# A change to a kernel

A Trainium2 kernel in Tile for eight cores. Each change is traced through the code before it is run; then its result is given, and at the end why.

## The inputs

From the reference program:

~~~python
D_MODEL = 1024
BATCH = 1
SEQ = 1024
DEPTH = 2
N_EVEN = (DEPTH + 1) // 2
N_ODD = DEPTH // 2
CHUNK = 128
EPS = 1e-6
F32 = jnp.float32
RET_HEADS = 4
RET_DK = 256
RET_DV = 256
RET_QK = RET_HEADS * RET_DK
RET_V = RET_HEADS * RET_DV
ROPE_BASE = 10000.0
SSD_INNER = D_MODEL
SSD_HEADDIM = 64
SSD_HEADS = SSD_INNER // SSD_HEADDIM
SSD_GROUPS = 2
SSD_HPG = SSD_HEADS // SSD_GROUPS
SSD_STATE = 128
SSD_CONV = 4
SSD_CONV_CH = SSD_INNER + 2 * SSD_GROUPS * SSD_STATE
IN_SIZES = (RET_QK, RET_QK, RET_V, RET_V, SSD_INNER, SSD_CONV_CH, SSD_HEADS)
IN_PROJ = sum(IN_SIZES)
MIX_WIDTH = RET_V + SSD_INNER
S5_GROUP = 16
S5_GROUPS = D_MODEL // S5_GROUP
S5_STATE = 64
D_FF = 4 * D_MODEL
kernel_name = "hybrid_retention_ssd_s5_trunk"
~~~

The reference program's inputs, by name, type and shape, before any split over the cores:

~~~text
x: bfloat16 [1, 1024, 1024]
pre_mix_norm: bfloat16 [2, 1024]
post_mix_norm: bfloat16 [2, 1024]
pre_mlp_norm: bfloat16 [2, 1024]
post_mlp_norm: bfloat16 [2, 1024]
w_in: bfloat16 [1, 1024, 6672]
conv_w: bfloat16 [1, 4, 1536]
conv_b: bfloat16 [1, 1536]
dt_bias: bfloat16 [1, 16]
a_log: bfloat16 [1, 16]
d_ssd: bfloat16 [1, 16]
ssd_norm: bfloat16 [1, 1024]
w_out: bfloat16 [1, 2048, 1024]
lam_re: bfloat16 [1, 64, 64]
lam_im: bfloat16 [1, 64, 64]
log_step: bfloat16 [1, 64]
b_re: bfloat16 [1, 64, 64, 16]
b_im: bfloat16 [1, 64, 64, 16]
c_re: bfloat16 [1, 64, 16, 64]
c_im: bfloat16 [1, 64, 16, 64]
d_s5: bfloat16 [1, 1024]
w_glu_a: bfloat16 [1, 1024, 1024]
w_glu_b: bfloat16 [1, 1024, 1024]
w_up: bfloat16 [2, 1024, 4096]
w_down: bfloat16 [2, 4096, 1024]
~~~

## The kernel

This version passes the check below. Parts that the changes do not touch are left out, as marked.

~~~python
import math
from contextlib import ExitStack
import numpy as np
import concourse.bass as bass
import concourse.tile as tile
from concourse import mybir
from concourse.masks import make_identity
from concourse.libnrt import PhysicalAddress, get_dma_mask_from_physical
from concourse.kernels.custom_comms.operand import DstId, remote_transfer
from concourse.kernels.custom_comms.mesh import tile_mesh_alltoall_device, tile_mesh_allgather_device
BF = mybir.dt.bfloat16
F32 = mybir.dt.float32
I32 = mybir.dt.int32
ACT = mybir.ActivationFunctionType
ALU = mybir.AluOpType
CORES = ("core_a", "core_b", "hbm")
GROUPS = [list(range(8))]
EPS = 1e-6
TWO_PI = 2.0 * math.pi
MAGIC = 12582912.0
C1 = 6.28125
C2 = TWO_PI - 6.28125
def input_shard_spec():
    g = (None, CORES, None)
    return {
        "dt_bias": (None, "hbm"),
        "a_log": (None, "hbm"),
        "d_ssd": (None, "hbm"),
        "ssd_norm": (None, "hbm"),
        "w_up": (None, None, "hbm"),
        "w_down": (None, "hbm", None),
        "lam_re": g,
        "lam_im": g,
        "log_step": (None, CORES),
        "b_re": (None, CORES, None, None),
        "b_im": (None, CORES, None, None),
        "c_re": (None, CORES, None, None),
        "c_im": (None, CORES, None, None),
        "d_s5": (None, CORES),
    }
def _bf16_table():
    ang = np.arange(1024, dtype=np.float64)[:, None] * 10000.0 ** (-np.arange(128, dtype=np.float64) / 128)[None, :]
    cs = np.stack([np.cos(ang), np.sin(ang)], 0).reshape(2, 8, 128, 128).transpose(1, 3, 0, 2)
    out = np.zeros((8, 128, 640))
    for c in range(8):
        out[c, :, 0:512] = np.stack([cs[c], cs[c ^ 1]], 2).reshape(128, 512)
        half = c % 2
        block = [half * 4 + i for i in range(4)] + [8 + half, 10 + half]
        for i, b in enumerate(block):
            for t in range(4):
                out[c, 12 * t + b, 512 + 6 * t + i] = 1.0
            out[c, 48 + b, 512 + 24 + i] = 1.0
        for i in range(5):
            out[c, 60 + i, 512 + 30 + i] = 1.0
    return out
def _decay_columns():
    log_g = np.log1p(-(2.0 ** (-5.0 - np.arange(4, dtype=np.float64))))
    m = np.arange(128, dtype=np.float64)[:, None]
    gch = np.broadcast_to(np.exp(128.0 * log_g), (128, 4))
    out = []
    for core in range(8):
        half = core % 2
        halo = np.ones((128, 1))
        if core < 2:
            halo[3 * core:3 * core + 3] = 0.0
        lg = np.tile(log_g[2 * half:2 * half + 2], 2)
        xi = np.exp((m + 1.0) * lg)
        out.append(np.concatenate([np.exp((127.0 - m) * lg) / 16.0, np.exp(-(m + 1.0) * lg) / 16.0, xi, xi * xi, gch,
                                   halo], 1))
    return np.stack(out).astype(np.float32)
class PairLink:
    def __init__(self, tc, dsts, sends):
        self.tc, self.stack = tc, ExitStack()
        self.cc = self.stack.enter_context(tc.collective(replica_groups=GROUPS, shared_outs=dsts, sems=sends + 1))
        self.slots = list(self.cc.sems)
        self.passed = self.cc.remote_sem_update_broadcast(self.slots[sends]).ins
    def send(self, dst, src):
        cc, slot = self.cc, self.slots.pop(0)
        for arm in self.tc.SwitchCoreId([mybir.EngineType.Pool], n=128):
            ps = arm.pa.phys
            pa = PhysicalAddress.from_phys(ps ^ 1)
            cc.remote_dma_fused([remote_transfer(dst_ids=[DstId(rid=pa.rid, pnc=pa.pnc)],
                                                 dma_engine_mask=get_dma_mask_from_physical(ps, ps ^ 1),
                                                 remote_sem=slot.sem, src=src, dst=dst)])
        cc.wait_inc(slot, 16, acquire=[dst])
        if len(self.slots) == 1:
            cc.wait_inc(self.slots[0], self.passed.remote_sem_inc(), acquire=[dst])
            self.stack.close()
def kernel(tc, ins, outs):
    import ml_dtypes
    nc = tc.nc
    out = outs[0]
    bt_d = nc.inline_tensor(_bf16_table().astype(ml_dtypes.bfloat16), name="bf16_table")
    dc_d = nc.inline_tensor(_decay_columns(), name="decay_cols")
    x = ins["x"][0]
    V, S, G, PE = nc.vector, nc.scalar, nc.gpsimd, nc.tensor
    class Pinned:
        def __init__(self, engine):
            self.engine = engine
        def __getattr__(self, name):
            call = getattr(self.engine, name)
            return lambda *a, **k: tc.keep_in_program_order(call(*a, **k))
    def wait_for(ins, earlier):
        tc.add_manual_dep(ins.ins, earlier.ins.name,
                          mybir.DependencyInfo(mybir.DependencyClass.Sync, mybir.DependencyReason.DATA),
                          reason="leave the DMA queues to the exchange")
    with (
        tc.sbuf_pool(name="const", bufs=1) as cp,
        tc.sbuf_pool(name="work", bufs=1) as wp,
        tc.sbuf_pool(name="wring", bufs=8) as ring,
        tc.psum_pool(name="psum", bufs=5) as pp,
        tc.psum_pool(name="psacc", bufs=1) as pacc,
        tc.psum_pool(name="psaux", bufs=1) as paux,
    ):
        def ps_f32(name="mm"):
            return pp.tile([128, 512], F32, name=name, tag="mm")
        def ps_bf(name="tr"):
            return pp.tile([128, 1024], BF, name=name, tag="mm")
        def aux_f32():
            return paux.tile([128, 512], F32, name="aux", tag="aux")
        def aux_bf():
            return paux.tile([128, 1024], BF, name="auxb", tag="aux")
        pid = nc.sync.partition_id()
        half_ = pid % 2
        mate = pid // 2 * 2 + (pid + 1) % 2
        xa = wp.tile([128, 1024], BF, name="xa")
        xb = wp.tile([128, 1024], BF, name="xb", tag="X1")
        xh = wp.tile([6, 1024], BF, name="xh", tag="v")
        rows = cp.tile([33, 128], BF, name="rows")
        S.dma_start(out=rows[0:16, :], in_=ins["pre_mix_norm"].rearrange("d (k p) -> (d k) p", p=128))
        S.dma_start(out=rows[16:32, :], in_=ins["pre_mlp_norm"].rearrange("d (k p) -> (d k) p", p=128))
        S.dma_start(out=rows[32:33, :], in_=ins["d_s5"][:, :])
        crow = cp.tile([64, 128], BF, name="crow")
        S.dma_start(out=crow[0:48, :], in_=ins["conv_w"][0].rearrange("t (k p) -> (t k) p", p=128))
        S.dma_start(out=crow[48:60, :], in_=ins["conv_b"].rearrange("a (k p) -> (a k) p", p=128))
        S.dma_start(out=crow[60:64, :], in_=ins["ssd_norm"].rearrange("a (k p) -> (a k) p", p=128))
        nc.sync.dma_start(out=xa[:], in_=x[bass.ds(pid * 128, 128), :])
        nc.sync.dma_start(out=xb[:], in_=x[bass.ds(mate * 128, 128), :])
        nc.sync.dma_start(out=xh[0:3], in_=x[bass.ds((pid * 128 + 1021) % 1024, 3), :])
        nc.sync.dma_start(out=xh[3:6], in_=x[bass.ds((mate * 128 + 1021) % 1024, 3), :])
        dcol = cp.tile([128, 21], F32, name="dcol")
        nc.sync.dma_start(out=dcol[:], in_=dc_d[bass.ds(pid, 1), :, :].rearrange("a p c -> (a p) c"))
        win = ins["w_in"][0].rearrange("(k p) c -> p k c", p=128)
        wdt = cp.tile([128, 8, 8], BF, name="wdt")
        nc.sync.dma_start(out=wdt[:], in_=win[:, :, bass.ds(half_ * 8 + 6656, 8)])
        btab = cp.tile([128, 640], BF, name="btab")
        nc.sync.dma_start(out=btab[:], in_=bt_d[bass.ds(pid, 1), :, :].rearrange("a p c -> (a p) c"))
        rt = btab[:, 0:512].rearrange("p (c s r) -> p c s r", c=2, s=2)
        sel = btab[0:64, 512:640]
        hp = cp.tile([128, 3, 8], BF, name="hp")
        for i, nm in enumerate(("dt_bias", "a_log", "d_ssd")):
            G.dma_start(out=hp[:, i, :], in_=ins[nm][0].partition_broadcast(128))
        def wblock(src, k, n, behind=None):
            t = ring.tile([128, k, n], BF, name="w", tag="w")
            d = nc.sync.dma_start(out=t[:], in_=src)
            if behind is not None:
                wait_for(d, behind)
            return t
        def win_block(c0):
            return wblock(win[:, :, bass.ds(half_ * 512 + c0, 512)], 8, 512)
        w_x = win_block(5120)
        w_bc = ring.tile([128, 8, 2, 128], BF, name="w", tag="w")
        for i in range(2):
            nc.sync.dma_start(out=w_bc[:, :, i, :], in_=win[:, :, bass.ds(half_ * 128 + 6144 + 256 * i, 128)])
        w_k = win_block(1024)
        w_v = win_block(2048)
        w_q = win_block(0)
        w_z = win_block(4096)
        w_g = win_block(3072)
        lstep = cp.tile([128, 8], BF, name="lstep")
        b1 = cp.tile([128, 8, 16], BF, name="b1")
        b2 = cp.tile([128, 8, 16], BF, name="b2")
        bre = ins["b_re"][0].rearrange("g p c -> p g c")
        bim = ins["b_im"][0].rearrange("g p c -> p g c")
        cn1 = cp.tile([128, 128], BF, name="cn1")
        cn2 = cp.tile([128, 128], BF, name="cn2")
        cre = ins["c_re"][0].rearrange("g c p -> (g c) p")
        cim = ins["c_im"][0].rearrange("g c p -> (g c) p")
        wb = cp.tile([128, 4, 1024], BF, name="wb")
        def late_params(behind):
            def late(d):
                wait_for(d, behind)
            lam = wp.tile([16, 128], BF, name="lam")
            for half in range(2):
                sl = slice(64 * half, 64 * half + 64)
                late(nc.sync.dma_start(out=lam[0:8, sl], in_=ins["lam_re"][0]))
                late(nc.sync.dma_start(out=lam[8:16, sl], in_=ins["lam_im"][0]))
            late(nc.sync.dma_start(out=lstep[:], in_=ins["log_step"][0].partition_broadcast(128)))
            late(nc.sync.dma_start(out=b1[0:64], in_=bre))
            late(nc.sync.dma_start(out=b1[64:128], in_=bim))
            late(nc.sync.dma_start(out=b2[0:64], in_=bim))
            late(nc.sync.dma_start(out=b2[64:128], in_=bre))
            late(nc.sync.dma_start(out=cn1[:, 0:64], in_=cre))
            late(nc.sync.dma_start(out=cn1[:, 64:128], in_=cim))
            late(nc.sync.dma_start(out=cn2[:, 0:64], in_=cim))
            late(nc.sync.dma_start(out=cn2[:, 64:128], in_=cre))
            for i in range(2):
                late(nc.sync.dma_start(out=wb[:, 2 * i, :], in_=ins["post_mix_norm"][i].partition_broadcast(128)))
                late(nc.sync.dma_start(out=wb[:, 2 * i + 1, :], in_=ins["post_mlp_norm"][i].partition_broadcast(128)))
            return lam
        ident = cp.tile([128, 128], BF, name="ident")
        make_identity(nc, ident[:])
        tri = cp.tile([128, 128], BF, name="tri")
# ... lines 204 to 206 left out
        ones = cp.tile([128, 128], BF, name="ones")
        G.memset(ones[:], 1.0)
        one_col = cp.tile([128, 1], F32, name="one_col")
        G.memset(one_col[:], 1.0)
        bdmask = cp.tile([128, 128], BF, name="bdmask")
# ... lines 212 to 217 left out
        parm = cp.tile([128, 2], F32, name="parm")
        V.tensor_reduce(out=parm[:, 0:1], in_=bdmask[:].rearrange("p (q r c) -> p r q c", r=2, c=16)[:, 0],
                        axis=mybir.AxisListType.XY, op=ALU.max)
        V.tensor_reduce(out=parm[:, 1:2], in_=bdmask[:].rearrange("p (q r c) -> p r q c", r=2, c=16)[:, 1],
                        axis=mybir.AxisListType.XY, op=ALU.max)
        sgn = cp.tile([128, 1], F32, name="sgn")
        G.memset(sgn[0:64, :], -1.0)
# ... lines 225 to 227 left out
        cols = cp.tile([128, 33], F32, name="cols")
        V.tensor_copy(cols[:], cps[:, 0:33])
        G = Pinned(nc.gpsimd)
        mhalf = cp.tile([128, 4], F32, name="mhalf")
        G.memset(mhalf[:], -0.5)
        def rsqrt_eps(dst, src):
            V.tensor_scalar(out=dst, in0=src, scalar1=EPS, scalar2=None, op0=ALU.add)
            G.tensor_tensor(out=dst, in0=dst, in1=mhalf[0:dst.shape[0], 0:dst.shape[1]], op=ALU.pow)
        def to_channels(hb, col0, dst):
            for n in range(2):
                tp = ps_bf()
# ... lines 239 to 241 left out
                if n == 0:
                    V.tensor_tensor(out=dst[:, 0:4, :], in0=tp[:, 0:512].rearrange("p (k r) -> p k r", k=4),
                                    in1=cols[:, col0:col0 + 4].unsqueeze(2).to_broadcast([128, 4, 128]), op=ALU.mult)
                else:
                    for k in range(4):
                        last = S.activation(out=dst[:, 4 + k, :], in_=tp[:, k * 128:(k + 1) * 128], func=ACT.Copy,
                                     scale=cols[:, col0 + 4 + k:col0 + 5 + k])
            return last
        def pre_norm(hb, col0, dst, name, hn_tag):
            ssq = wp.tile([128, 2], F32, name=name + "_ssq")
            for n in range(2):
                junk = wp.tile([128, 512], BF, name="junkq")
                S.activation(out=junk[:], in_=hb[:, n * 512:(n + 1) * 512], func=ACT.Square, scale=1.0 / 32.0,
                             accum_out=ssq[:, n:n + 1])
            r = wp.tile([128, 1], F32, name=name + "_r")
            V.tensor_scalar(out=r[:], in0=ssq[:, 0:1], scalar1=ssq[:, 1:2], scalar2=EPS, op0=ALU.add, op1=ALU.add)
            G.tensor_tensor(out=r[:], in0=r[:], in1=mhalf[:, 0:1], op=ALU.pow)
            hn = wp.tile([128, 1024], BF, name="hn", tag=hn_tag)
            for n in range(2):
                sl = slice(n * 512, (n + 1) * 512)
                V.tensor_scalar(out=hn[:, sl], in0=hb[:, sl], scalar1=r[:], scalar2=None, op0=ALU.mult)
            return to_channels(hn[:], col0, dst)
        hT = wp.tile([128, 8, 2, 131], BF, name="hT")
        for s, xs_ in enumerate((xa, xb)):
            pre_norm(xs_[:], 0, hT[:, :, s, 3:131], f"n0{s}", ("hn", "hb")[s])
        junkh = wp.tile([6, 1024], BF, name="junkh", tag="junk")
        ssqh = wp.tile([6, 1], F32, name="ssqh")
        S.activation(out=junkh[:], in_=xh[:], func=ACT.Square, scale=1.0 / 32.0, accum_out=ssqh[:])
        rsqrt_eps(ssqh[:], ssqh[:])
        V.tensor_tensor(out=ssqh[:], in0=ssqh[:], in1=dcol[0:6, 20:21], op=ALU.mult)
        hnh = wp.tile([6, 1024], BF, name="hnh", tag="kr")
# ... lines 273 to 278 left out
        def hrow(k, s):
            return hT[:, k, s, 3:131]
# ... lines 281 to 284 left out
        dt = wp.tile([128, 16], F32, name="dt")
        aneg = wp.tile([128, 16], F32, name="aneg")
        sp1 = wp.tile([128, 16], F32, name="sp1")
        S.activation(out=aneg[:].rearrange("p (s h) -> p s h", s=2), in_=hp[:, 1:2, :].to_broadcast([128, 2, 8]),
                     func=ACT.Exp)
# ... lines 290 to 294 left out
        S.activation(out=sp1[:], in_=sp1[:], func=ACT.Exp)
        S.activation(out=sp1[:], in_=sp1[:], func=ACT.Ln, bias=one_col[:])
        V.scalar_tensor_tensor(out=dt[:], in0=dt[:], scalar=0.0, in1=sp1[:], op0=ALU.max, op1=ALU.add)
        dA = wp.tile([128, 16], F32, name="dA")
        V.scalar_tensor_tensor(out=dA[:], in0=dt[:], scalar=-1.0, in1=aneg[:], op0=ALU.mult, op1=ALU.mult)
        dAh = wp.tile([128, 2, 16], BF, name="dAh")
# ... lines 301 to 304 left out
        ccols = cp.tile([128, 34], F32, name="ccols")
        V.tensor_copy(ccols[:], ccp[:, 0:34])
        dconv = cp.tile([128, 4, 6, 128], BF, name="dconv")
# ... lines 308 to 312 left out
        PE = Pinned(nc.tensor)
        xbcT = wp.tile([128, 6, 2, 131], BF, name="xbcT")
        for i in range(6):
            p = ps_f32()
            for k in range(8):
                w = w_x[:, k, i * 128:(i + 1) * 128] if i < 4 else w_bc[:, k, i - 4, :]
                PE.matmul(p[:, 0:262], w, hT[:, k].rearrange("p s r -> p (s r)"), start=k == 0, stop=k == 7)
            S.copy(xbcT[:, i].rearrange("p s r -> p (s r)"), p[:, 0:262])
# ... lines 321 to 325 left out
        cs = wp.tile([128, 32], F32, name="cs")
        V.tensor_copy(cs[:], csp[:, 0:32])
        dst_ = wp.tile([128, 16], F32, name="dst_")
        V.tensor_tensor(out=dst_[:], in0=cs[:, 16:32], in1=cs[:, 0:16], op=ALU.subtract)
        S.activation(out=dst_[:], in_=dst_[:], func=ACT.Exp)
        V.tensor_tensor(out=dst_[:], in0=dst_[:], in1=dt[:], op=ALU.mult)
        ecs = wp.tile([128, 32], F32, name="ecs")
        S.activation(out=ecs[:], in_=cs[:], func=ACT.Exp)
        a1 = wp.tile([128, 8, 2, 80], BF, name="a1")
        tdec = wp.tile([128, 2, 2, 8], BF, name="tdec")
# ... lines 336 to 341 left out
        xsr = wp.tile([128, 2, 640], BF, name="xsr")
# ... lines 343 to 354 left out
        def per_head(ap):
            return ap.rearrange("p (s h) -> p s h", s=2).unsqueeze(3).to_broadcast([128, 2, 8, 64])
        X1 = wp.tile([128, 2, 8, 64], BF, name="X1", tag="X1")
        X2 = wp.tile([128, 2, 8, 64], BF, name="X2", tag="X2")
        X3 = wp.tile([128, 2, 8, 64], BF, name="X3", tag="X3")
# ... lines 360 to 366 left out
        r1 = wp.tile([128, 8, 2, 80], BF, name="r1")
        tile_mesh_alltoall_device(tc, r1[:].rearrange("p d s f -> p d (s f)"), a1[:].rearrange("p d s f -> p d (s f)"),
                                  replica_groups=GROUPS)
        def chunk(ap, t):
            i = 4 * (t // 2)
            return ap[:, i:i + 4:3] if t % 2 == 0 else ap[:, i + 1:i + 3]
        r1f = r1[:].rearrange("p d s f -> p (d s) f")
        r1d = wp.tile([128, 16, 8], F32, name="r1d")
        G.tensor_tensor(out=r1d[:], in0=r1f[:, :, 64:72], in1=r1f[:, :, 72:80], op=ALU.add)
        b1o = wp.tile([128, 16, 64], BF, name="b1o")
        tmp1 = wp.tile([128, 2, 64], F32, name="tmp1")
# ... lines 378 to 384 left out
        s1 = wp.tile([128, 8, 2, 64], BF, name="s1")
        tile_mesh_alltoall_device(tc, s1[:].rearrange("p d s f -> p d (s f)"),
                                  b1o[:].rearrange("p (d s) f -> p d (s f)", s=2), replica_groups=GROUPS)
        rcos = rt[:, 0].unsqueeze(2).to_broadcast([128, 2, 2, 128])
        rsin = rt[:, 1].unsqueeze(2).to_broadcast([128, 2, 2, 128])
        def rotary_T(w, name):
            o = wp.tile([128, 2, 4, 128], BF, name=name)
            pa, pb = ps_f32(), ps_f32()
            for half, pt in ((0, pa), (1, pb)):
                p4 = pt[:].rearrange("p (s h r) -> p s h r", s=2, h=2)
                for h in range(2):
                    c = h * 256 + half * 128
                    for k in range(8):
                        PE.matmul(p4[:, :, h, :], w[:, k, c:c + 128], hT[:, k, :, 3:131], start=k == 0, stop=k == 7)
            p1 = pa[:].rearrange("p (s h r) -> p s h r", s=2, h=2)
            p2 = pb[:].rearrange("p (s h r) -> p s h r", s=2, h=2)
            t = [wp.tile([128, 2, 2, 128], BF, name=f"rot{i}") for i in range(4)]
# ... lines 402 to 411 left out
        v = wp.tile([128, 2, 512], BF, name="v", tag="v")
# ... lines 413 to 417 left out
        kr = wp.tile([128, 4, 2, 128], BF, name="kr")
# ... lines 419 to 422 left out
        for h in range(4):
            if h % 2:
                S.activation(out=kr[:, h].rearrange("p a b -> p (a b)"), in_=tp[:, h * 256:(h + 1) * 256],
                             func=ACT.Copy, scale=dcol[:, h:h + 1])
            else:
                V.tensor_scalar(out=kr[:, h].rearrange("p a b -> p (a b)"), in0=tp[:, h * 256:(h + 1) * 256],
                                scalar1=dcol[:, h:h + 1], scalar2=None, op0=ALU.mult)
        a2 = wp.tile([128, 8, 2, 128], BF, name="a2")
        for h in range(4):
            s, hh = divmod(h, 2)
            p = ps_f32()
            for half in range(2):
                PE.matmul(p[:, half * 256:(half + 1) * 256], kr[:, h, half, :], v[:, s, hh * 256:(hh + 1) * 256],
                          start=True, stop=True)
            a2_done = (V.tensor_copy if h % 2 else S.copy)(
                a2[:, :, s, hh * 64:(hh + 1) * 64].rearrange("p d (a e) -> p d a e", a=2),
                p[:].rearrange("p (a d e) -> p d a e", a=2, d=8))
        r2 = wp.tile([128, 8, 2, 128], BF, name="r2")
        tile_mesh_alltoall_device(tc, r2[:].rearrange("p d s f -> p d (s f)"), a2[:].rearrange("p d s f -> p d (s f)"),
                                  replica_groups=GROUPS)
        w_o = [wblock(ins["w_out"][0][bass.ds(half_ * 512 + 1024 * i, 512), :].rearrange("(k p) c -> p k c", p=128),
                      4, 1024, behind=a2_done) for i in range(2)]
        gch = cp.tile([128, 4, 64], F32, name="gch")
        V.tensor_copy(gch[:], dcol[:, 16:20].unsqueeze(2).to_broadcast([128, 4, 64]))
        r2f = r2[:].rearrange("p d s f -> p (d s) f")
        b2o = wp.tile([128, 16, 128], BF, name="b2o", tag="a2")
        tmp2 = wp.tile([128, 2, 128], F32, name="tmp2")
# ... lines 450 to 455 left out
        s2 = wp.tile([128, 8, 2, 128], BF, name="s2")
        tile_mesh_alltoall_device(tc, s2[:].rearrange("p d s f -> p d (s f)"),
                                  b2o[:].rearrange("p (d s) f -> p d (s f)", s=2), replica_groups=GROUPS)
        rmask = cp.tile([128, 4, 128], BF, name="rmask")
        for h in range(4):
            V.tensor_scalar(out=rmask[:, h, :], in0=tri[:], scalar1=dcol[:, 4 + h:5 + h], scalar2=None, op0=ALU.mult)
        qT = rotary_T(w_q, "qT")
        bcT = wp.tile([128, 2, 2, 128], BF, name="bcT")
# ... lines 464 to 471 left out
        cbm = wp.tile([128, 2, 128], BF, name="cbm")
# ... lines 473 to 477 left out
        seg = wp.tile([128, 16, 128], F32, name="seg")
        Lm = wp.tile([128, 16, 128], BF, name="Lm")
# ... lines 480 to 497 left out
        sc = wp.tile([128, 4, 128], BF, name="sc")
        V.tensor_tensor(out=sc[:], in0=sp[:].rearrange("p (h r) -> p h r", h=4), in1=rmask[:], op=ALU.mult)
        Mm = wp.tile([128, 16, 128], BF, name="Mm")
# ... lines 501 to 505 left out
        zg = wp.tile([128, 2, 2, 512], BF, name="zg")
# ... lines 507 to 511 left out
        yT = wp.tile([128, 2, 8, 128], BF, name="yT", tag="yT")
        ys = wp.tile([128, 2, 512], F32, name="ys", tag="Lm")
        ysn = wp.tile([128, 2, 512], BF, name="ysn", tag="b1o")
        ssq2 = wp.tile([128, 2], F32, name="ssq2")
        s1v = s1[:].rearrange("p d s (h q) -> p s h d q", h=8)
        yr = wp.tile([128, 2, 512], BF, name="yr", tag="kr")
        st6 = wp.tile([128, 4, 6], F32, name="st6")
        mv = wp.tile([128, 4, 2], F32, name="mv")
        rr = wp.tile([128, 4], F32, name="rr")
        def ssd_mm(s):
            pd = ps_f32()
            PE.matmul(pd[:], ident[:], X3[:, s].rearrange("p h q -> p (h q)"),
                      start=True, stop=False, skip_group_check=True)
            for hh in range(8):
                PE.matmul(pd[:, hh * 64:(hh + 1) * 64], Mm[:, s * 8 + hh, :], X1[:, s, hh, :], start=False,
                          stop=hh == 7, skip_group_check=True)
            po = ps_f32()
            s1c = wp.tile([128, 8, 64], BF, name=f"s1c{s}")
            (V.tensor_copy if s else S.copy)(s1c[:].rearrange("p h (d q) -> p h d q", d=8), s1v[:, s])
            PE.matmul(po[:], bcT[:, 1, s, :], s1c[:].rearrange("p h q -> p (h q)"), start=True, stop=True)
            return po, pd
        def ssd_el(s):
# ... lines 534 to 539 left out
            junk = wp.tile([128, 512], BF, name="junkq")
# ... lines 541 to 545 left out
        def ssd_tr(s):
            tp = ps_bf()
            for k in range(4):
                PE.transpose(tp[:, k * 128:(k + 1) * 128], ysn[:, s, k * 128:(k + 1) * 128], ident[:])
            V.tensor_tensor(out=yT[:, s, 4:8, :], in0=tp[:, 0:512].rearrange("p (k r) -> p k r", k=4),
                            in1=ccols[:, 30:34].unsqueeze(2).to_broadcast([128, 4, 128]), op=ALU.mult)
        def ret_mm(s):
            p = ps_f32()
            hs = slice(2 * s, 2 * s + 2)
            for h in range(2):
                o = p[:, h * 256:(h + 1) * 256]
# ... lines 557 to 564 left out
        def ret_el(s):
            hs, p = slice(2 * s, 2 * s + 2), r_ps[s]
            V.tensor_tensor(out=rr[:, hs], in0=mv[:, hs, 1], in1=dcol[:, 12 + 2 * s:14 + 2 * s], op=ALU.mult)
            rsqrt_eps(rr[:, hs], rr[:, hs])
            V.tensor_tensor(out=rr[:, hs], in0=rr[:, hs], in1=dcol[:, 8 + 2 * s:10 + 2 * s], op=ALU.mult)
            for h in range(2):
                V.tensor_scalar(out=yr[:, s, h * 256:(h + 1) * 256], in0=p[:, h * 256:(h + 1) * 256],
                                scalar1=mv[:, 2 * s + h, 0:1], scalar2=rr[:, 2 * s + h:2 * s + h + 1],
                                op0=ALU.subtract, op1=ALU.mult)
            V.tensor_tensor(out=yr[:, s], in0=yr[:, s], in1=zg[:, 1, s], op=ALU.mult)
        def ret_tr(s):
            tp = ps_bf()
            for k in range(4):
                PE.transpose(tp[:, k * 128:(k + 1) * 128], yr[:, s, k * 128:(k + 1) * 128], ident[:])
            S.copy(yT[:, s, 0:4, :], tp[:, 0:512].rearrange("p (k r) -> p k r", k=4))
# ... lines 580 to 594 left out
        def ffn_load(layer, part, behind, blocks=range(4)):
            up = ins["w_up"][layer].rearrange("(k p) f -> p k f", p=128)
            dn = ins["w_down"][layer].rearrange("(k p) c -> p k c", p=128)
            if part == "up":
                return [wblock(up[:, :, n * 512:(n + 1) * 512], 8, 512, behind) for n in blocks]
            return [wblock(dn[:, n * 4:(n + 1) * 4, :], 4, 1024, behind) for n in blocks]
        s5 = {}
        def s5_tables():
            lp = aux_bf()
            PE.transpose(lp[:, 0:16], lam[:], ident[0:16, 0:16])
            lr = cp.tile([128, 8], F32, name="lr")
            li = cp.tile([128, 8], F32, name="li")
            V.tensor_scalar(out=lr[:], in0=lp[:, 0:8], scalar1=-1e-4, scalar2=None, op0=ALU.min)
            V.tensor_copy(li[:], lp[:, 8:16])
            delta = cp.tile([128, 8], F32, name="delta")
            S.activation(out=delta[:], in_=lstep[:], func=ACT.Exp)
            dr = cp.tile([128, 8], F32, name="dr")
            th = cp.tile([128, 8], F32, name="th")
            V.tensor_tensor(out=dr[:], in0=lr[:], in1=delta[:], op=ALU.mult)
            V.tensor_tensor(out=th[:], in0=li[:], in1=delta[:], op=ALU.mult)
            def reduce_angle(dst, src, shape, name):
                n = cp.tile(shape, F32, name=name)
                V.tensor_scalar(out=n[:], in0=src, scalar1=1.0 / TWO_PI, scalar2=MAGIC, op0=ALU.mult, op1=ALU.add)
                V.tensor_scalar(out=n[:], in0=n[:], scalar1=MAGIC, scalar2=None, op0=ALU.subtract)
                V.scalar_tensor_tensor(out=dst, in0=n[:], scalar=-C1, in1=src, op0=ALU.mult, op1=ALU.add)
                V.scalar_tensor_tensor(out=dst, in0=n[:], scalar=-C2, in1=dst, op0=ALU.mult, op1=ALU.add)
            reduce_angle(th[:], th[:], [128, 8], "rn0")
            turn = cp.tile([128, 8], F32, name="turn")
            V.tensor_scalar(out=turn[:], in0=th[:], scalar1=1.0 / TWO_PI, scalar2=None, op0=ALU.mult)
            itau = cp.tile([128, 9], F32, name="itau")
            G.iota(itau[:], pattern=[[1, 9]], base=0, channel_multiplier=0, allow_small_or_imprecise_dtypes=True)
            ij = cp.tile([128, 128], F32, name="ij")
            G.iota(ij[:], pattern=[[1, 128]], base=0, channel_multiplier=0, allow_small_or_imprecise_dtypes=True)
            pang = cp.tile([128, 9, 8], F32, name="pang")
            pmag = cp.tile([128, 9, 8], F32, name="pmag")
# ... lines 630 to 634 left out
            thh = cp.tile([128, 8], F32, name="thh")
            S.activation(out=thh[:], in_=dr[:], func=ACT.Tanh, scale=0.5)
            phi = cp.tile([128, 8], F32, name="phi")
            phr = cp.tile([128, 8], F32, name="phr")
# ... lines 639 to 641 left out
            ang = wp.tile([128, 8, 128], F32, name="ang", tag="s2")
            V.tensor_tensor(out=ang[:], in0=phi[:].unsqueeze(2).to_broadcast([128, 8, 128]),
                            in1=ij[:].unsqueeze(1).to_broadcast([128, 8, 128]), op=ALU.mult)
            SAFE = 3.1415925
            hpi = cp.tile([128, 1], F32, name="hpi")
            V.memset(hpi[:], math.pi / 2)
            def sincos(dst_c, dst_s, src, shape, name):
                w2 = wp.tile(shape, F32, name=name + "2", tag="a2")
                V.tensor_scalar(out=w2[:], in0=src, scalar1=MAGIC, scalar2=MAGIC, op0=ALU.add, op1=ALU.subtract)
                V.tensor_tensor(out=w2[:], in0=src, in1=w2[:], op=ALU.subtract)
                S.activation(out=dst_s, in_=w2[:], func=ACT.Sin, scale=2.0 * SAFE)
                S.activation(out=w2[:], in_=w2[:], func=ACT.Abs)
                S.activation(out=dst_c, in_=w2[:], func=ACT.Sin, scale=-2.0 * SAFE, bias=hpi[:])
            pc = cp.tile([128, 9, 8], F32, name="pc")
            psn = cp.tile([128, 9, 8], F32, name="psn")
            sincos(pc[:], psn[:], pang[:], [128, 9, 8], "sc0")
            sh = cp.tile([128, 8], F32, name="sh")
            S.activation(out=sh[:], in_=th[:], func=ACT.Sin, scale=0.5)
            cosT = wp.tile([128, 8, 128], BF, name="cosT", tag="v")
            sinT = wp.tile([128, 8, 128], BF, name="sinT", tag="a1")
            sincos(cosT[:], sinT[:], ang[:], [128, 8, 128], "sc1")
            pr = cp.tile([128, 9, 8], F32, name="pr")
            pi = cp.tile([128, 9, 8], F32, name="pi")
            V.tensor_tensor(out=pr[:], in0=pmag[:], in1=pc[:], op=ALU.mult)
            V.tensor_tensor(out=pi[:], in0=pmag[:], in1=psn[:], op=ALU.mult)
            nr = cp.tile([128, 8], F32, name="nr")
            t8 = cp.tile([128, 8], F32, name="t8")
# ... lines 669 to 673 left out
            den = cp.tile([128, 8], F32, name="den")
# ... lines 675 to 678 left out
            co = cp.tile([128, 2, 8], F32, name="co")
# ... lines 680 to 686 left out
            cos_ = cp.tile([128, 2, 8], F32, name="cos_")
            V.tensor_scalar(out=cos_[:], in0=co[:], scalar1=sgn[:], scalar2=None, op0=ALU.mult)
            def bc16(ap):
                return ap.unsqueeze(2).to_broadcast([128, 8, 16])
            Xb = cp.tile([128, 8, 16], F32, name="Xb")
            Yb = cp.tile([128, 8, 16], F32, name="Yb")
            tb = cp.tile([128, 8, 16], F32, name="tb")
# ... lines 694 to 702 left out
            Xc = cp.tile([128, 8, 16], F32, name="Xc")
            Yc = cp.tile([128, 8, 16], F32, name="Yc")
# ... lines 705 to 708 left out
            def poly(dsts, A, B, t0, nt, sub):
                sh4 = [128, nt, 8, 16]
                pt1 = wp.tile([128, 9, 8, 16], F32, name="pt1", tag="Lm")
                pt2 = wp.tile([128, 9, 8, 16], F32, name="pt2", tag="a2")
                V.tensor_tensor(out=pt1[:, 0:nt], in0=A[:].unsqueeze(1).to_broadcast(sh4),
                                in1=pr[:, t0:t0 + nt, :].unsqueeze(3).to_broadcast(sh4), op=ALU.mult)
                G.tensor_tensor(out=pt2[:, 0:nt], in0=B[:].unsqueeze(1).to_broadcast(sh4),
                                in1=pi[:, t0:t0 + nt, :].unsqueeze(3).to_broadcast(sh4), op=ALU.mult)
                for dst, view in dsts:
                    V.tensor_tensor(out=dst, in0=view(pt1[:, 0:nt]), in1=view(pt2[:, 0:nt]),
                                    op=ALU.subtract if sub else ALU.add)
            def whole(ap):
                return ap
            Wuv = wp.tile([128, 2, 2, 8, 128], BF, name="Wuv", tag="seg")
            WO = cp.tile([128, 2, 8, 4, 2, 32], BF, name="WO", tag="dconv")
            G.memset(WO[:], 0.0)
            yield
            for i in range(2):
                E = wp.tile([128, 8, 8, 16], BF, name="E", tag=("r1", "xbcT")[i])
                if i == 0:
                    poly([(E[:], whole)], Xb, Yb, 0, 8, False)
                else:
                    Yn = cp.tile([128, 8, 16], F32, name="Yn")
# ... lines 732 to 740 left out
            PF = wp.tile([128, 9, 8, 16], BF, name="PF", tag="xsr")
# ... lines 742 to 749 left out
            Xbb = cp.tile([128, 128], BF, name="Xbb")
            V.tensor_copy(Xbb[:], Xb[:].rearrange("p g c -> p (g c)"))
            KT = wp.tile([128, 8, 128], BF, name="KT", tag="hT")
# ... lines 753 to 759 left out
            dec = wp.tile([128, 8, 128], F32, name="dec", tag="s2")
# ... lines 761 to 765 left out
        def post_norm(banks, wi, res, name, hb, h32=None, eps=None):
            ssq = wp.tile([128, 2], F32, name=name + "_pssq")
            fw = []
            for n in range(2):
                sl = slice(n * 512, (n + 1) * 512)
                junk = wp.tile([128, 512], BF, name="junkq")
                S.activation(out=junk[:], in_=banks[n], func=ACT.Square, scale=1.0 / 32.0, accum_out=ssq[:, n:n + 1])
                t = wp.tile([128, 512], F32, name=f"pn{n}")
                V.tensor_tensor(out=t[:], in0=banks[n], in1=wb[:, wi, sl], op=ALU.mult)
                fw.append(t)
            r = wp.tile([128, 1], F32, name=name + "_pr")
            V.tensor_scalar(out=r[:], in0=ssq[:, 0:1], scalar1=ssq[:, 1:2], scalar2=EPS if eps is None else eps,
                            op0=ALU.add, op1=ALU.add)
            G.tensor_tensor(out=r[:], in0=r[:], in1=mhalf[:, 0:1], op=ALU.pow)
            def add(dst):
                for n in range(2):
                    sl = slice(n * 512, (n + 1) * 512)
                    V.scalar_tensor_tensor(out=dst[:, sl], in0=fw[n][:], scalar=r[:], in1=res[:, sl],
                                           op0=ALU.mult, op1=ALU.add)
            add(hb)
            return lambda: add(h32)
        def scaled_eps(h32, name):
            junk = wp.tile([128, 1024], BF, name="junk")
            ssq = wp.tile([128, 1], F32, name=name + "_ssq")
            S.activation(out=junk[:], in_=h32, func=ACT.Square, scale=1.0 / 32.0, accum_out=ssq[:])
            e4 = wp.tile([128, 1], F32, name=name + "_e4")
            V.tensor_scalar(out=e4[:], in0=ssq[:], scalar1=EPS, scalar2=None, op0=ALU.add)
            V.scalar_tensor_tensor(out=e4[:], in0=e4[:], scalar=EPS, in1=e4[:], op0=ALU.mult, op1=ALU.mult)
            return e4
        def out_proj(s, acc, i, last):
            for m in range(2):
                for k in range(4):
                    PE.matmul(acc[m][:], yT[:, s, 4 * i + k, :], w_o[i][:, k, m * 512:(m + 1) * 512],
                              start=i == 1 and k == 0, stop=last and k == 3)
        ups0 = ffn_load(0, "up", ys_0)
        part_in = wp.tile([128, 1024], BF, name="part_in")
        hTp = wp.tile([128, 8, 128], BF, name="hTp")
        link = PairLink(tc, [part_in[:], hTp[:]], 3)
        opart = [ps_f32() for m in range(2)]
        om = [pacc.tile([128, 512], F32, name=f"acc{n}") for n in range(2)]
        out_proj(1, opart, 1, False)
        ret_tr(1)
        out_proj(0, om, 1, False)
        out_proj(1, opart, 0, True)
        part = wp.tile([128, 1024], BF, name="part")
        S.copy(part[:, 0:512], opart[0][:])
        part_done = V.tensor_copy(part[:, 512:1024], opart[1][:])
        dns0 = ffn_load(0, "down", part_done, range(2))
        ret_tr(0)
        link.send(part_in[:], part[:])
        out_proj(0, om, 0, False)
        for m in range(2):
            PE.matmul(om[m][:], ident[:], part_in[:, m * 512:(m + 1) * 512], start=False, stop=True)
        h1 = wp.tile([128, 1024], F32, name="h1", tag="h1")
        hb = wp.tile([128, 1024], BF, name="hb")
        h1_f32 = post_norm([t[:] for t in om], 0, xa[:], "pm0", hb[:], h1[:])
        def ffn(layer, hb, h32, h32_add, name, ups, dns, link, part_in, hTp, meanwhile=lambda step: None):
            hT2 = wp.tile([128, 8, 128], BF, name="hT2", tag="hT23")
            sent = to_channels(hb, 16 + 8 * layer, hT2)
            dns = dns(sent)
            h32_add()
            link.send(hTp[:], hT2[:])
            e4 = scaled_eps(h32, name)
            meanwhile(-1)
            f_own = wp.tile([128, 16, 128], BF, name="f_own", tag="zg")
            f_pair = wp.tile([128, 16, 128], BF, name="f_pair", tag="yT")
            def up_proj(h, dst, n):
                p = ps_f32()
                for j in range(4):
                    for k in range(8):
                        PE.matmul(p[:, j * 128:(j + 1) * 128], ups[n][:, k, j * 128:(j + 1) * 128], h[:, k, :],
                                  start=k == 0, stop=k == 7)
                rl = wp.tile([128, 512], BF, name=f"rl{n % 2}")
                S.activation(out=rl[:], in_=p[:], func=ACT.Relu)
                V.tensor_tensor(out=dst[:, n * 4:(n + 1) * 4, :].rearrange("p a b -> p (a b)"), in0=rl[:],
                                in1=rl[:], op=ALU.mult)
            def down_proj(f, acc, last):
                for m in range(2):
                    for j in range(16):
                        PE.matmul(acc[m][:], f[:, j, :], dns[j // 4][:, j % 4, m * 512:(m + 1) * 512],
                                  start=j == 0, stop=last and j == 15)
                        if not last and m == 0 and j == 7:
                            meanwhile(9)
                        if not last and m == 1 and j == 11:
                            add_pair(acc[0], 0)
                    if last and m == 0:
                        meanwhile(8)
            def add_pair(acc, m):
                PE.matmul(acc[:], ident[:], part_in[:, m * 512:(m + 1) * 512], start=False, stop=True)
            for step, (own, n) in enumerate(((1, 0), (1, 1), (0, 0), (0, 1), (1, 2), (0, 2), (1, 3), (0, 3))):
                up_proj(hT2 if own else hTp, f_own if own else f_pair, n)
                meanwhile(step)
            pacc_ = [ps_f32() for m in range(2)]
            down_proj(f_pair, pacc_, True)
            part = wp.tile([128, 1024], BF, name="part")
            S.copy(part[:, 0:512], pacc_[0][:])
            V.tensor_copy(part[:, 512:1024], pacc_[1][:])
            link.send(part_in[:], part[:])
            acc = [pacc.tile([128, 512], F32, name=f"acc{n}") for n in range(2)]
            down_proj(f_own, acc, False)
            add_pair(acc[1], 1)
            return [t[:] for t in acc], e4
        facc, e4 = ffn(0, hb[:], h1[:], h1_f32, "f0", ups0, lambda d: dns0 + ffn_load(0, "down", d, range(2, 4)),
                        link, part_in, hTp, meanwhile=lambda step: next(s5_steps) if step in (-1, 0, 7, 8, 9) else None)
        h2 = wp.tile([128, 1024], F32, name="h2")
        hb = wp.tile([128, 1024], BF, name="hb")
        h2_f32 = post_norm(facc, 1, h1[:], "pf0", hb[:], h2[:], eps=e4[:])
        Wuv, KT, WO, dec, cosT, sinT = (s5[k] for k in ("Wuv", "KT", "WO", "dec", "cosT", "sinT"))
        wga = ins["w_glu_a"][0].rearrange("(k p) c -> p k c", p=128)
        wgb = ins["w_glu_b"][0].rearrange("(k p) c -> p k c", p=128)
        w_glu = [[wblock(w[:, :, n * 512:(n + 1) * 512], 8, 512) for w in (wga, wgb)] for n in range(2)]
        hT3 = wp.tile([128, 8, 128], BF, name="hT3", tag="hT23")
        sent = pre_norm(hb[:], 8, hT3, "n1", "hn")
        ups1 = ffn_load(1, "up", sent)
        h2_f32()
        uT = wp.tile([128, 8, 128], BF, name="uT", tag="X1")
        tile_mesh_alltoall_device(tc, uT[:], hT3[:], replica_groups=GROUPS)
        uv = uT[:].rearrange("p r (j t) -> p t (r j)", t=8)
        PQ = wp.tile([128, 2, 8, 129], BF, name="PQ", tag="Mm")
        G.memset(PQ[:, :, :, 0:1], 0.0)
        pq_ = [ps_f32() for q in range(4)]
        for i in range(2):
            for r in range(2):
                for t in range(8):
                    for q in range(4):
                        c = (i * 2 + r) * 128
                        PE.matmul(pq_[q][:, c:c + 128], Wuv[32 * q:32 * q + 32, i, r, 7 - t, :],
                                  uv[32 * q:32 * q + 32, t, :], start=t == 0, stop=t == 7,
                                  tile_position=(32 * q, 0), skip_group_check=True)
        yo = [ps_f32() for hf in range(2)]
        for hf in range(2):
            for tt in range(4):
                t = hf * 4 + tt
                for tau in range(t + 1):
                    PE.matmul(yo[hf][:, tt * 128:(tt + 1) * 128], KT[:, tau, :], uv[:, t - tau, :],
                              start=(tt == 0 and tau == 0), stop=False, skip_group_check=True)
        w1, w2, z = [], [], []
        for hf in range(2):
            w1.append(wp.tile([128, 4, 128], F32, name=f"w1{hf}", tag=("b1o", "X2")[hf]))
            w2.append(wp.tile([128, 4, 128], F32, name=f"w2{hf}", tag=("kT", "qT")[hf]))
            z.append(wp.tile([128, 4, 128], BF, name=f"z{hf}"))
            for qq in range(2):
                q = hf * 2 + qq
                gs = slice(2 * q, 2 * q + 2)
                V.tensor_tensor(out=w1[hf][:, 2 * qq:2 * qq + 2, :],
                                in0=pq_[q][:, 0:256].rearrange("p (r j) -> p r j", r=2), in1=cosT[:, gs, :], op=ALU.mult)
                V.tensor_tensor(out=w2[hf][:, 2 * qq:2 * qq + 2, :],
                                in0=pq_[q][:, 256:512].rearrange("p (r j) -> p r j", r=2), in1=sinT[:, gs, :], op=ALU.mult)
        for hf in range(2):
            gs = slice(4 * hf, 4 * hf + 4)
            (V if hf else G).tensor_tensor(out=w1[hf][:], in0=w1[hf][:], in1=w2[hf][:], op=ALU.add)
            V.tensor_tensor_scan(out=z[hf][:].rearrange("p q j -> p (q j)"),
                                 data0=dec[:, gs, :].rearrange("p q j -> p (q j)"),
                                 data1=w1[hf][:].rearrange("p q j -> p (q j)"), initial=0.0, op0=ALU.mult, op1=ALU.add)
            for i, table in ((0, cosT), (1, sinT)):
                (V if hf else G).tensor_tensor(out=PQ[:, i, gs, 1:129], in0=z[hf][:], in1=table[:, gs, :], op=ALU.mult)
        y2 = wp.tile([128, 8, 128], BF, name="y2", tag="X3")
        y2v = y2[:].rearrange("p r (j t) -> p t (r j)", t=8)
        for hf in range(2):
            p = yo[hf]
            for tt in range(4):
                t = hf * 4 + tt
                for i in range(2):
                    for r in range(2):
                        for q in range(4):
                            PE.matmul(p[32 * q:32 * q + 32, tt * 128:(tt + 1) * 128], WO[:, i, t, q, r, :],
                                      PQ[:, i, 2 * q + r, 0:128], start=False, stop=(i == 1 and r == 1),
                                      tile_position=(0, 32 * q), skip_group_check=True)
            S.activation(out=y2v[:, hf * 4:hf * 4 + 4, :], in_=p[:].rearrange("p (t j) -> p t j", t=4),
                         func=ACT.Gelu_apprx_tanh)
        yG = wp.tile([128, 8, 128], BF, name="yG", tag="s1")
        tile_mesh_alltoall_device(tc, yG[:], y2[:], replica_groups=GROUPS)
        part_in = wp.tile([128, 1024], BF, name="part_in")
        hTp = wp.tile([128, 8, 128], BF, name="hTp")
        link1 = PairLink(tc, [part_in[:], hTp[:]], 2)
        m1 = wp.tile([128, 1024], F32, name="m1", tag="zg")
        for n in range(2):
            sl = slice(n * 512, (n + 1) * 512)
            wA, wB = w_glu[n]
            pa, pb = ps_f32(), ps_f32()
            for k in range(8):
                PE.matmul(pb[:], yG[:, k, :], wB[:, k, :], start=k == 0, stop=k == 7)
            for k in range(8):
                PE.matmul(pa[:], yG[:, k, :], wA[:, k, :], start=k == 0, stop=k == 7)
            sg = wp.tile([128, 512], F32, name=f"sg{n}", tag=f"pn{n}")
            S.activation(out=sg[:], in_=pb[:], func=ACT.Tanh, scale=0.5)
            V.tensor_scalar(out=sg[:], in0=sg[:], scalar1=1.0, scalar2=0.5, op0=ALU.add, op1=ALU.mult)
            V.tensor_tensor(out=m1[:, sl], in0=pa[:], in1=sg[:], op=ALU.mult)
        h3 = wp.tile([128, 1024], F32, name="h3", tag="h1")
        hb = wp.tile([128, 1024], BF, name="hb")
        h3_f32 = post_norm([m1[:, 0:512], m1[:, 512:1024]], 2, h2[:], "pm1", hb[:], h3[:])
        facc, e4 = ffn(1, hb[:], h3[:], h3_f32, "f1", ups1, lambda d: ffn_load(1, "down", d), link1, part_in, hTp)
        ho = wp.tile([128, 1024], BF, name="ho", tag="hn")
        post_norm(facc, 3, h3[:], "pf1", ho[:], eps=e4[:])
        for n in range(2):
            sl = slice(n * 512, (n + 1) * 512)
            hg = ring.tile([128, 8, 512], BF, name="w", tag="w")
            tile_mesh_allgather_device(tc, hg[:], ho[:, sl], "R p f -> S p R f", replica_groups=GROUPS)
            nc.sync.dma_start(out=out[0].rearrange("(r p) f -> p r f", p=128)[:, :, sl], in_=hg[:])
~~~

## The check

Each version is built for the chip and then run in the instruction-level simulator with its race detector on. The run must end, and the outputs must be finite and agree with the reference within bounds. A version can fail by a data race, a semaphore race, a deadlock, NaN or inf, wrong values, a read of memory that it has not written, or a refusal by the build. The simulator fills memory that was never written with NaN and refuses most reads of bytes that still belong to an earlier tile. Tile gives a tile its slot at its first write; tiles of one tag take their slots in the order in which the code first writes them, while other ready work may be reordered; a deadlock over slots is found when the kernel is built. The race detector takes semaphore waits and drains, with what follows from them, as order. Queue order serves between TensorE's matmuls and transposes, except in the row-tile case below; on another engine it does not order a compute instruction's write after an earlier compute instruction's read, whatever the distance. It also counts as data races, when nothing orders them, two engines on one PSUM bank and 32-partition quadrant, reads included; two matmuls from different row tiles of one tiling mode into one bank and quadrant; and two Pool instructions in which different Q7 cores both read or both write the same 16 partitions, the cores being counted from each operand's start partition. A wait on an engine's compute instruction covers its earlier compute instructions. Most reads of SBUF or PSUM bytes last written under another tensor's name are refused, padding included.

## Change 1, to the kernel above

~~~diff
--- before.py
+++ after.py
@@ -5,7 +5,7 @@
 import concourse.tile as tile
 from concourse import mybir
 from concourse.masks import make_identity
-from concourse.libnrt import PhysicalAddress, get_dma_mask_from_physical
+from concourse.libnrt import PhysicalAddress, get_dma_mask_from_physical, logical_to_physical_core_id
 from concourse.kernels.custom_comms.operand import DstId, remote_transfer
 from concourse.kernels.custom_comms.mesh import tile_mesh_alltoall_device, tile_mesh_allgather_device
 BF = mybir.dt.bfloat16
@@ -957,8 +957,28 @@
         facc, e4 = ffn(1, hb[:], h3[:], h3_f32, "f1", ups1, lambda d: ffn_load(1, "down", d), link1, part_in, hTp)
         ho = wp.tile([128, 1024], BF, name="ho", tag="hn")
         post_norm(facc, 3, h3[:], "pf1", ho[:], eps=e4[:])
-        for n in range(2):
-            sl = slice(n * 512, (n + 1) * 512)
-            hg = ring.tile([128, 8, 512], BF, name="w", tag="w")
-            tile_mesh_allgather_device(tc, hg[:], ho[:, sl], "R p f -> S p R f", replica_groups=GROUPS)
-            nc.sync.dma_start(out=out[0].rearrange("(r p) f -> p r f", p=128)[:, :, sl], in_=hg[:])
+        hg = [ring.tile([128, 8, 512], BF, name="w", tag="w") for n in range(2)]
+        with tc.collective(replica_groups=GROUPS, shared_outs=[t[:] for t in hg], sems=3) as cc:
+            passed = cc.remote_sem_update_broadcast(cc.sems[2]).ins
+            arrivals = {}
+            for arm in tc.SwitchCoreId([mybir.EngineType.Pool, mybir.EngineType.SP], n=512):
+                rank = arm.logical % 8
+                ps = arm.pa.phys
+                peers = {r: logical_to_physical_core_id(arm.logical - rank + r, arm.node_id_4) for r in range(8)}
+                for n in range(2):
+                    if rank:
+                        pa = PhysicalAddress.from_phys(peers[0], node_id=arm.node_id_4)
+                        cc.remote_dma_fused([remote_transfer(
+                            dst_ids=[DstId(rid=pa.rid, pnc=pa.pnc)],
+                            dma_engine_mask=get_dma_mask_from_physical(ps, peers[0]), remote_sem=cc.sems[n].sem,
+                            src=ho[:, n * 512:(n + 1) * 512], dst=hg[n][:, rank, :])])
+                    else:
+                        count = sum(get_dma_mask_from_physical(peers[r], ps).bit_count() for r in range(1, 8))
+                        cc.wait_inc(cc.sems[n], count, acquire=[hg[n][:]])
+                if not rank:
+                    nc.sync.dma_start(out=out[0, 0:128, :], in_=ho[:])
+                    for n in range(2):
+                        sl = slice(n * 512, (n + 1) * 512)
+                        nc.sync.dma_start(out=out[0, 128:1024, :].rearrange("(r p) f -> p r f", p=128)[:, :, sl],
+                                          in_=hg[n][:, 1:8, :])
+            cc.wait_inc(cc.sems[2], passed.remote_sem_inc(), acquire=[hg[1][:]])
~~~

### Trace

1. Hunks in order.
   - Hunk 1 adds the import `logical_to_physical_core_id`, used at build time only.
   - Hunk 2 removes two passes of `tile_mesh_allgather_device` into a `ring` tile of tag "w", each followed by a store of one half of all 1024 rows on every core.
   - It adds two "w" tiles `hg[0]`, `hg[1]` of [128, 8, 512], one collective with three semaphores, and a switch on Pool and SP with `n=512`.
   - In the switch, nonzero ranks send `ho` halves to rank 0, and rank 0 waits and stores. A last wait on `cc.sems[2]` follows.
   - No PSUM bank and no new pool tag appears.

2. Space. `ring` has 8 buffers, and one tile is 8·512·2 = 8192 bytes per partition, the size of the old `hg` and of a weight block. The slots already exist, so there is no growth.

3. Can two `hg` tiles be live at once? The last "w" tiles before them are `ups1` (4) and layer 1's down blocks (4), eight in all. `hg[0]` and `hg[1]` take the next two slots, those of `ups1[0]` and `ups1[1]`. Their last readers are `up_proj(..., 0)` and `up_proj(..., 1)` at steps 0 to 3, both before `down_proj`. No earlier tile waits on `hg`, so no slot cycle arises.

4. Who may write a remote `hg` too early? Rank 5 writes `hg[n][:, 5, :]` into rank 0, where the slot once held weights. Both tiles are given as `shared_outs=[t[:] for t in hg]`, the form in which `PairLink` hands over `part_in` and `hTp`. The collective's ready signals, for which peers wait, stand between rank 0's release of its slot and the send. All cores trace the same allocation, so the address agrees.

5. Address arithmetic. Rank 1: `peers[0]` comes from `arm.logical - 1 + 0`, the group's first core. Rank 4: `arm.logical - 4`. Rank 7: `arm.logical - 7`. Each takes its own `rank` column of 512 elements. The seven destinations are disjoint, and column 0 is left unwritten. Source `ho[:, n*512:(n+1)*512]` is [128, 512] and destination `hg[n][:, rank, :]` is [128, 512], both bf16. Partitions stay in dim 0, as the Trainium skill's SBUF page requires.

6. Semaphore counts. The sender uses `get_dma_mask_from_physical(ps, peers[0])` and rank 0 counts `get_dma_mask_from_physical(peers[r], ps).bit_count()` over r = 1..7. With the receiver's `ps` equal to the sender's `peers[0]`, the arguments are the same pair in the same order, so each sum equals what is sent. `PairLink` waits the literal 16 for one send. If the helper yields 16 bits for a pair, that literal and this count follow one rule, and a full set of 16-bit masks would give 112. A narrower mask is counted too.

7. Can a partial count satisfy the wait? The Trainium skill's DMA page warns that an intermediate value of a semaphore does not tell which bytes landed. Seven senders share `sems[n]`, but rank 0 waits for the whole sum, and each sender posts to it once per half. The two halves use `sems[0]` and `sems[1]`, so half 1 cannot fill half 0's count. This is closed by `sems=3` and `cc.sems[n]`.

8. Unequal arms: rank 0 alone executes `cc.wait_inc(cc.sems[n], count, ...)`. On ranks 1 to 7 nothing increments their `sems[0]` or `sems[1]`, and they do not wait, so no hang follows. Rank 0's increments are all waited before its collective closes. Whether the builder accepts arms that acquire different things is not settled by a printed line. The choice between sending and waiting is a Python `if rank` on the arm, so each arm is itself straight code.

9. The third semaphore. `passed = cc.remote_sem_update_broadcast(cc.sems[2]).ins` is issued by every core before the switch. Its wait `cc.wait_inc(cc.sems[2], passed.remote_sem_inc(), ...)` is outside the switch and so runs on every core. This matches `PairLink`, where broadcast and wait also pair on the last slot. No core's broadcast depends on a send, so no cycle of waits is formed.

10. Reads on rank 0. The store `in_=hg[n][:, 1:8, :]` reads exactly columns 1 to 7, each written by its rank and acquired by `acquire=[hg[n][:]]` earlier in the same arm. Column 0, never written as `hg`, is skipped. SP is in the switch's engine list, so its DMAs are legal there, and Tile orders them behind the acquire.

11. Rank 0's rows. `out[0, 0:128, :]` takes `ho`, whose row p is sequence row p of core 0, as the load `x[bass.ds(pid * 128, 128), :]` shows. `out[0, 128:1024, :]` with `(r p)` gives r = 0..6 to `hg` columns 1..7: column 1 to rows 128..255, column 4 to rows 512..639, column 7 to rows 896..1023. These are disjoint from the first store, and the two halves are disjoint in columns.

12. Lifetime of `ho`. The sends and the store only read it. `post_norm(facc, 3, ...)` wrote both halves through `add(hb)` on VectorE before that, and Tile's dependency on `ho` holds the Pool sends and SP's store. Nothing writes its tag "hn" afterwards.

13. What do ranks 1 to 7 leave in `out`? The removed code stored 1024 rows on every core. The new code stores only under `if not rank`, so those seven cores never write `out`. If the comparison reads each core's copy, unwritten memory is NaN and the run fails. If it takes the output of the group's first core, all rows are there. The printed check does not say which, and no printed line declares an output layout. The change is built consistently around rank 0 being the holder.

14. Remaining builder matters: `from_phys(..., node_id=...)`, `arm.node_id_4` and `n=512` are new beside `PairLink`'s forms, and the Trainium skill does not say what they take. `arrivals` is unused and harmless. No DMA transpose stands near these remote writes, so the skill's transpose hang does not apply.

15. Weighing. The sums agree, the addresses are disjoint, the slots are free and unwritten bytes are not read. The riskiest new access is the remote write into `hg` on rank 0 and its read, closed by `cc.wait_inc(cc.sems[n], count, acquire=[hg[n][:]])` with the full mask sum. The open risk is seven cores with an unwritten `out`, which would show as NaN, followed by a refusal over the switch. The forecast is a narrow pass.

Verdict before the run: it passes the check (chance of passing: 57 in 100).

### Result

The version passed the check.

## Why change 1 passed

A near version read memory that it had not written, or went out of bounds:

~~~text
concourse.bass_interp.WorkerFailure: Worker process crashed during simulation: 2 (exit code 1), 3 (exit code 1), 4 (exit code 1), 6 (exit code 1), 7 (exit code 1), 8 (exit code 1)
Worker 2 raised RuntimeError: Attempt to read data for sbuf tensor w_3102 (id: 271) accessed memory that's potentially conflicting with
- w_2016 (line 154, id: 218)
(The other workers' errors are in this exception's `raised`, and on stderr.)
~~~

From that version to this one:

~~~diff
--- before.py
+++ after.py
@@ -962,5 +962,5 @@
             passed = cc.remote_sem_update_broadcast(cc.sems[2]).ins
             arrivals = {}
-            for arm in tc.SwitchCoreId([mybir.EngineType.Pool], n=512):
+            for arm in tc.SwitchCoreId([mybir.EngineType.Pool, mybir.EngineType.SP], n=512):
                 rank = arm.logical % 8
                 ps = arm.pa.phys
@@ -976,8 +976,9 @@
                         count = sum(get_dma_mask_from_physical(peers[r], ps).bit_count() for r in range(1, 8))
                         cc.wait_inc(cc.sems[n], count, acquire=[hg[n][:]])
+                if not rank:
+                    nc.sync.dma_start(out=out[0, 0:128, :], in_=ho[:])
+                    for n in range(2):
+                        sl = slice(n * 512, (n + 1) * 512)
+                        nc.sync.dma_start(out=out[0, 128:1024, :].rearrange("(r p) f -> p r f", p=128)[:, :, sl],
+                                          in_=hg[n][:, 1:8, :])
             cc.wait_inc(cc.sems[2], passed.remote_sem_inc(), acquire=[hg[1][:]])
-        nc.sync.dma_start(out=out[0, 0:128, :], in_=ho[:])
-        for n in range(2):
-            sl = slice(n * 512, (n + 1) * 512)
-            nc.sync.dma_start(out=out[0, 128:1024, :].rearrange("(r p) f -> p r f", p=128)[:, :, sl],
-                              in_=hg[n][:, 1:8, :])
~~~

The place most easily broken is the read of `hg`. Only rank 0 receives pushes, in columns 1 to 7 of both tiles; on the other seven ranks no instruction writes an `hg` byte. The line that keeps this right is `if not rank:` around the stores, inside an arm that now also runs on SP.

The near version switched only `[mybir.EngineType.Pool]` and stored after the collective on every core. There `in_=hg[n][:, 1:8, :]` on a nonzero rank read a slot still holding an earlier weight block. Worker 2's message says so: the read of `w_3102` conflicts with `w_2016`. The stores that differ read only `ho` and `hg`, so `w_3102` is an `hg` tile. Six workers are listed as crashed, and only worker 2's error is printed. The rule comes from the message and the check: most reads of bytes last written under another tensor's name are refused.

On rank 0 the count holds the store. `cc.wait_inc(cc.sems[n], count, acquire=[hg[n][:]])` executes nothing itself; it declares a total, and a dependent inside an arm waits for that arm's count. The store is such a dependent, and `count` sums the masks the seven senders use. Column 0 is never read, because those rows come from `ho`.

On a chip. No chip run of this version is shown, and a pass in the simulator leaves that open.

The trace in hindsight. The forecast was right. Step 10 decided it, with step 13 noting that the store stands under `if not rank`; no step said that a store on the other ranks would read old bytes.

Step 8 is false where it says rank 0 "alone executes" the wait: `cc.wait_inc` executes nothing by default, and the join pads the other arms up to the largest announced total, which its "nothing increments" leaves out. Step 9 is false in the same way where it says that the wait on `cc.sems[2]` "runs on every core": the line only declares a count, for which later accesses of `hg[1]` and the end of the kernel wait. Recounts hold: 8192 bytes, 112, rows 128 to 1023.

The pass settles step 13's doubt that seven cores' unwritten `out` might fail the check, step 8's over arms that acquire different things, and step 14's over the new builder arguments. Step 4 rested on a guess about the ready signals.

To carry over. When an all-gather becomes a gather to one core, check that every read of the receive tile sits in the arm of the core that receives, and reads only the columns that are sent.
